# A change to a kernel

A Trainium2 kernel in Tile. Each change is traced through the code before it is run; then its result is given, and at the end why.

## The inputs

From the reference program:

~~~python
D_MODEL = 1024
BATCH = 1
SEQ = 512
DEPTH = 2
N_A_LAYERS = DEPTH // 2
N_B_LAYERS = DEPTH - N_A_LAYERS
CONV_WIDTH = 31
HEAD_DIM = 64
N_HEADS = D_MODEL // HEAD_DIM
N_KV_HEADS = N_HEADS // 4
GROUP = N_HEADS // N_KV_HEADS
WINDOW = 128
BLOCK = 128
N_BUCKETS = 32
MAX_DISTANCE = 128
D_FF = -(-8 * D_MODEL // (3 * 256)) * 256
EPS = 1e-6
NEG_INF = -1e30
kernel_name = "yoco_conformer_swa_sink_hybrid"
_drawn_inputs = setup_inputs
def setup_inputs(seed: int = 0) -> dict:
    key = jax.random.key(seed)
    ks = jax.random.split(key, 24)
    f32 = jnp.float32
    D, HD, KVD = D_MODEL, N_HEADS * HEAD_DIM, N_KV_HEADS * HEAD_DIM
    nrm = lambda k, shape, scale: jax.random.normal(k, shape, f32) * scale
    gain = lambda k, shape: 1.0 + 0.05 * jax.random.normal(k, shape, f32)
    return {
        "x": jax.random.normal(ks[0], (BATCH, SEQ, D), f32),
        "norm_mix": gain(ks[1], (DEPTH, D)),
        "norm_ffn": gain(ks[2], (DEPTH, D)),
        "conv_w_pw1": nrm(ks[3], (N_A_LAYERS, D, 2 * D), D ** -0.5),
        "conv_b_pw1": nrm(ks[4], (N_A_LAYERS, 2 * D), 0.02),
        "conv_w_dw": nrm(ks[5], (N_A_LAYERS, CONV_WIDTH, D), CONV_WIDTH ** -0.5),
        "conv_b_dw": nrm(ks[6], (N_A_LAYERS, D), 0.02),
        "conv_ln_g": gain(ks[7], (N_A_LAYERS, D)),
        "conv_ln_b": nrm(ks[8], (N_A_LAYERS, D), 0.02),
        "conv_w_pw2": nrm(ks[9], (N_A_LAYERS, D, D), D ** -0.5),
        "conv_b_pw2": nrm(ks[10], (N_A_LAYERS, D), 0.02),
        "norm_kv": gain(ks[11], (D,)),
        "w_kv": nrm(ks[12], (D, 2 * KVD), D ** -0.5),
        "w_q": nrm(ks[13], (N_B_LAYERS, D, HD), D ** -0.5),
        "w_o": nrm(ks[14], (N_B_LAYERS, HD, D), HD ** -0.5),
        "sinks": nrm(ks[15], (N_B_LAYERS, N_HEADS), 0.5),
        "rel_bias": nrm(ks[16], (N_BUCKETS, N_HEADS), 0.5),
        "ffn_w_up": nrm(ks[17], (DEPTH, D, 2 * D_FF), D ** -0.5),
        "ffn_w_down": nrm(ks[18], (DEPTH, D_FF, D), D_FF ** -0.5),
        "norm_final": gain(ks[19], (D,)),
    }
def setup_inputs(seed=0):
    import zlib
    import numpy as np
    out = dict(_drawn_inputs(seed))
    spreads = {}
    factors = {'conv_b_pw1': 3.659, 'conv_ln_b': 4.162, 'norm_kv': 4.739, 'sinks': 8.0}
    for name, (base, spread) in spreads.items():
        noise = np.random.default_rng([zlib.crc32(name.encode()), seed]).standard_normal(out[name].shape)
        drawn = base * np.exp(spread * noise) if base else spread * noise
        out[name] = __import__('jax').numpy.asarray(drawn.astype(out[name].dtype))
    for name, factor in factors.items():
        out[name] = (out[name] * factor).astype(out[name].dtype)
    return out
~~~

## The kernel

This version passes the check below. Parts that the changes do not touch are left out, as marked.

~~~python
from contextlib import ExitStack, nullcontext
from itertools import chain
import numpy as np
import concourse.bass as bass
import concourse.tile as tile
from concourse import mybir
from concourse.masks import make_identity
from concourse._compat import with_exitstack
F32 = mybir.dt.float32
F32R = mybir.dt.float32r
AF = mybir.ActivationFunctionType
ALU = mybir.AluOpType
PSUM = bass.MemoryType.PSUM
DRAM = bass.MemoryType.DRAM
P = 128
D = 1024
S = 512
FF = 2816
KT = D // P
FT = FF // P
TAPS = 31
PAD = TAPS - 1
NH = 16
HD = 64
NBLK = S // P
BAND = 2 * P
NBUCKET = 32
EPS = 1e-6
NEG = -1e30
N_WARM = 6
HALVES0 = ((0, 3), (3, 11))
GROUPS0 = ((3, 7), (7, 11))
FIRST11 = (4, 5, 6, 7)
FIRST = [(4, "A11"), (3, "A12"), (4, "A12"), (5, "A11"), (8, "A12"), (5, "A12"),
         (6, "A11"), (7, "A11"), (9, "A12"), (6, "A12"), (10, "A12"), (7, "A12")]
N_MID = 2
LAST = FT // 2 - 1
STEPS1 = [("two", 0), ("up", 2), ("low", 0)]
TWO = [(p, a) for a in ("A11", "A12", "S4") for p in range(2)] + [(p, a) for p in range(2) for a in ("S1", "S2", "S3", "A22")]
for _p in range(3, LAST, 2):
    STEPS1 += [("up", _p), ("up", _p + 1), ("low", _p - 1)]
N_POOL = ((13, 13, 12, 12), (17, 15, 15, 15))
Q_HEADS = [g * 8 + s * 4 + j for g in range(2) for j in range(4) for s in range(2)]
HEAD_COLS = np.concatenate([np.arange(h * HD, (h + 1) * HD) for h in Q_HEADS])
PARAM_COLS = {}
_c = 0
# ... lines 47 to 51 left out
SEVEN = ("A11 B11", "S1 T1", "S2 T2", "A12 B21", "S3 T3", "S4 B22", "A22 T4")
def ups(pair):
    return [("up", 0, pair, half, which) for half in range(2) for which in range(2)]
SUMS = {"S1": ("A21", "A22"), "S2": ("A11", "S1"), "S3": ("A21", "A11"), "S4": ("A12", "S2")}
def blocks_of(kind, pair):
    return [(kind, pair, n.split()[0]) for n in SEVEN]
def part2_products(group):
    steps, held = [], []
    for pair in range(*group):
        names = [n.split()[0] for n in SEVEN]
        names = ["A11", "S1", "S2", "S4", "S3", "A22"][pair in FIRST11:]
        steps += [(pair, names[0])] + held
        held = [(pair, names.pop())]
# ... lines 65 to 68 left out
def chunk_plan():
    plan = []
    def pw2():
        for g in range(2):
            for kp in range(KT // 2):
                plan.append(("pw2", kp, g))
    def downs(lo, hi):
        for g in range(2):
            for kp in range(lo, hi):
                plan.append(("down", 0, kp, g))
    for part in range(2):
        pw2()
        for pair in range(*HALVES0[0]):
            plan.extend(ups(pair))
        if part == 0:
            plan.extend(("up0", *step) for step in FIRST[:N_MID])
        downs(*HALVES0[0])
        if part == 0:
            plan.extend(("up0", *step) for step in FIRST[N_MID:])
    for group in GROUPS0:
        plan.extend(("up0", *step) for step in part2_products(group))
        downs(*group)
    for part in range(2):
        for half in range(2):
            plan.append(("kv", part, half))
    for quarter in range(4):
        for half in range(2):
            plan.append(("q", half, quarter))
    for part in range(2):
        for g in range(2):
            for kp in range(2):
                plan.append(("o", part * 2 + kp, g))
    for kind, pair in STEPS1:
        plan.extend([("up", *step) for step in TWO] if kind == "two" else blocks_of(kind, pair))
    for g in range(2):
        plan.append(("down", 1, LAST, g))
    return plan
PLAN = chunk_plan()
NATIVE = {i for i in range(PLAN.index(("up", 0, 1, 0, 0)))}
UNITS = [c[:2] for c in PLAN if is_block(c) and c[2] == "S1"]
EARLY = (0, sum(u[0] == "up0" for u in UNITS), 9)
BLOCKS = [u + (f"A{a}",) for a in (11, 12, 21, 22) for u in UNITS]
CHUNKS = [("pw1", w * KT + ct) for ct in range(1, KT) for w in range(2)] + [
    c for c in dict.fromkeys(PLAN) if not is_block(c)] + BLOCKS
CHUNK_AT = {c: i for i, c in enumerate(CHUNKS)}
def lay_weights(w):
    out = np.empty((len(CHUNKS), P, 1024), np.float32)
    q = w["w_q"][0][:, HEAD_COLS]
    o = w["w_o"][0][HEAD_COLS, :]
    for i, c in enumerate(CHUNKS):
        if c[0] == "pw1":
            t = w["conv_w_pw1"][0][:, c[1] * P:(c[1] + 1) * P].reshape(KT, P, P)
# ... lines 121 to 172 left out
def hybrid_trunk(ctx: ExitStack, tc: tile.TileContext, xT, W, prm_in, wdw_in, sinks, relb, onehot, fin, lead, out):
    nc = tc.nc
    cpool = ctx.enter_context(tc.tile_pool(name="const", bufs=1))
    quads = ctx.enter_context(tc.tile_pool(name="quads", bufs=11))
    wpool = ctx.enter_context(tc.tile_pool(name="wts", bufs=4))
    tmp = ctx.enter_context(tc.tile_pool(name="tmp", bufs=5))
    small = ctx.enter_context(tc.tile_pool(name="small", bufs=4))
    ps = ctx.enter_context(tc.tile_pool(name="ps", bufs=8, space=PSUM))
    dpool = ctx.enter_context(tc.tile_pool(name="dram", bufs=1, space=DRAM))
    ctr = [0]
    def uid(s):
        ctr[0] += 1
        return f"{s}{ctr[0]}"
    def bank():
        return ps.tile([P, 512], F32, tag="bank", name=uid("bank"))
    def quad(dt=F32R):
        return quads.tile([P, 4, 512], dt, tag="quad", name=uid("quad"))
    def temp():
        return tmp.tile([P, 512], F32, tag="tmp", name=uid("tmp"))
    def f32(ap):
        return ap.bitcast(F32)
    stream = {"dma": 0, "split": 0, "use": 0}
    raws, splits = {}, {}
    DMA_AHEAD, SPLIT_AHEAD = 9, 3
    lo_engine = [nc.vector]
    biased = [None]
    latest = []
    summed, added, preparing, share, loaded, pooled, withheld = {}, set(), [iter(())], [0, 0], [], [None], []
    def is_sum(c):
        return is_block(c) and c[2][0] == "S"
    def chunk(c, name=None):
        if name is not None:
            c = c[:2] + (name,)
        if not is_sum(c):
            return W[CHUNK_AT[c]]
        assert c in added
        return summed[c]
    def load(upto):
        while stream["dma"] < min(len(PLAN), upto):
            i = stream["dma"]
            r = wpool.tile([P, 1024], F32, tag="raw", name=uid("raw"), bufs=6)
            loaded[:] = [nc.sync.dma_start(r, chunk(PLAN[i])).ins]
            raws[i] = r
            stream["dma"] += 1
    def pool_op(op):
        pooled[0] = op.ins
        return op
    def copy_sums(name, lo, hi):
        i = CHUNK_AT[UNITS[lo] + (SUMS[name][0],)]
        t = dpool.tile([P, hi - lo, 1024], F32, tag=uid("sum"), name=uid("sum"))
        for k in range(lo, hi):
            summed[UNITS[k] + (name,)] = t[:, k - lo]
        return nc.sync.dma_start(t, W[i:i + hi - lo].rearrange("u p c -> p u c")).ins
    def prepare():
        todo = []
        for r in range(len(UNITS) + 2):
            todo += [UNITS[u] + (s,) for s, u in (("S1", r), ("S3", r - 1), ("S2", r - 1), ("S4", r - 2))
                     if 0 <= u < len(UNITS)]
        for n, c in enumerate(todo):
            for ahead in todo[n + 6:n + 7]:
                if ahead not in summed:
                    with tc.issue_after(loaded[0]):
                        copy_sums(ahead[2], UNITS.index(ahead[:2]), UNITS.index(ahead[:2]) + 1)
            with tc.issue_after(pooled[0]):
                nc.gpsimd.dma_start(summed[c], chunk(c, SUMS[c[2]][1]), accum_op=ALU.add, max_dma_last_dim=4096)
            added.add(c)
            yield
    def split_weights(hi, lo, src):
        on_act = nc.scalar.copy(hi, src).ins
        with tc.issue_after(biased[0]) if biased[0] else nullcontext():
            latest[:] = [on_act, lo_engine[0].tensor_sub(lo, src, f32(hi)).ins]
    def advance():
        u = stream["use"]
        share[1] += share[0]
        while share[1] >= 1 and not withheld:
            share[1] -= 1
            next(preparing[0], None)
        load(u + DMA_AHEAD)
        while stream["split"] < min(len(PLAN), u + SPLIT_AHEAD):
            i = stream["split"]
            stream["split"] += 1
            if i in NATIVE:
                splits[i] = (raws.pop(i), None)
                continue
            hi = wpool.tile([P, 1024], F32R, tag="whi", name=uid("whi"))
            lo = wpool.tile([P, 1024], F32R, tag="wlo", name=uid("wlo"))
            splits[i] = (hi, lo)
# ... lines 260 to 267 left out
    def job(gen, *points):
        jobs.append([gen, points, 0])
    def due_at(points, g):
        for (g0, n0), (g1, n1) in zip(points, points[1:]):
            if g <= g1:
                return n0 + (n1 - n0) * (g - g0) / (g1 - g0)
        return 1 << 30
    def pace():
        g = seen[0] = seen[0] + 1
        for j in list(jobs):
            while j[2] < due_at(j[1], g):
                j[2] += 1
                if next(j[0], "end") == "end":
                    jobs.remove(j)
                    break
    def tick(n):
        while n > 0 and background:
            if next(background[0], "end") == "end":
# ... lines 286 to 288 left out
    def flush():
        for j in jobs:
            for _ in j[0]:
# ... lines 292 to 295 left out
    def get(*key):
# ... lines 297 to 307 left out
        return tuple(w and w.rearrange("p (a b) -> p a b", **sh) for w in (hi, lo))
    stamp = [None]
    def mm3(out, w, x, start, stop, **kw):
        if w[1] is None:
            stamp[0] = nc.tensor.matmul(out, w[0], x, start=start, stop=stop).ins
# ... lines 313 to 315 left out
        stamp[0] = nc.tensor.matmul(out, w[1], x[0], start=False, stop=stop, **kw).ins
    class Act:
        def __init__(self, n, w=512):
            self.per = 2048 // w
            self.q = [tuple(quads.tile([P, self.per, w], F32R, tag="quad", name=uid("quad")) for _ in range(2))
                      for _ in range(-(-n // self.per))]
# ... lines 322 to 324 left out
    class Pairs:
        def __init__(self, n, w=512):
            self.per = 1024 // w
            self.q = [quads.tile([P, self.per, 2, w], F32R, tag="quad", name=uid("quad")) for _ in range(-(-n // self.per))]
# ... lines 329 to 333 left out
    def mm2(out, w, x, start, stop):
        first, second = (w[0], x, out), (w[1], x[:, 0, :], out[:, 0, :])
        if stop:
            first, second = second, first
        nc.tensor.matmul(first[2], first[0], first[1], start=start, stop=False)
        nc.tensor.matmul(second[2], second[0], second[1], start=False, stop=stop)
    ALL = slice(0, S)
    HALF = (slice(0, 256), slice(256, 512))
# ... lines 342 to 345 left out
    w1 = [None] + [quads.tile([P, 2, KT, P], F32, tag="quad", name=uid("w1")) for _ in range(1, KT)]
    both = [wpool.tile([P, 1024], F32, tag="raw", name=uid("both"), bufs=6) for _ in range(KT // 2)]
# ... lines 348 to 382 left out
    for _ in range(N_WARM):
# ... lines 384 to 387 left out
    nc.gpsimd.memset(mean_m, 1.0 / D)
    mhalf = cpool.tile([P, 4], F32, tag="mhalf", name="mhalf")
    nc.gpsimd.memset(mhalf, -0.5)
    def col(name, i):
        c = PARAM_COLS[name] + i
        return prm[:, c:c + 1]
    class Rms:
        def __init__(self, bc, tok=ALL, eng=nc.gpsimd):
            self.acc = None
            self.bc, self.tok, self.w = bc, tok, tok.stop - tok.start
            self.eng = eng
            self.stage = 0
        def add(self, t):
            sq = temp()[:, 0:self.w]
            self.squared = nc.scalar.square(sq, t).ins
            if self.acc is None:
                self.acc = sq
            else:
                op = self.eng.tensor_add(sq, self.acc, sq)
                if self.eng is nc.gpsimd:
                    pool_op(op)
                self.acc = sq
        def step1(self):
            if self.stage:
                return
            self.stage = 1
            n = self.w // P
            st = bank()
            for i in range(n):
                mm = nc.tensor.matmul(st[:, i:i + 1], self.acc[:, i * P:(i + 1) * P], ones_c, start=i == 0, stop=i == n - 1)
            ms = small.tile([P, 4], F32, tag="ms", name=uid("ms"))
            nc.vector.tensor_scalar(ms[:, 0:n], st[:, 0:n], 1.0 / D, EPS, op0=ALU.mult, op1=ALU.add)
            self.rs = small.tile([P, 4], F32, tag="rs", name=uid("rs"))
            pool_op(nc.gpsimd.tensor_tensor(self.rs[:, 0:n], ms[:, 0:n], mhalf[:, 0:n], op=ALU.pow))
            self.diag = temp()[:, 0:self.w]
            if n == 4:
                nc.vector.tensor_mul(self.diag.rearrange("p (n q) -> p n q", n=n),
                                     ident.unsqueeze(1).to_broadcast([P, n, P]),
                                     self.rs.unsqueeze(2).to_broadcast([P, n, P]))
            else:
                for i in range(n):
                    self.turned = nc.scalar.mul(self.diag[:, i * P:(i + 1) * P], ident, self.rs[:, i:i + 1]).ins
            return mm.ins
        def step2(self):
            self.step1()
            if self.stage == 2:
                return self.bc[:, self.tok]
            self.stage = 2
            nc.scalar.copy(self.bc[:, self.tok], self.spread())
            return self.bc[:, self.tok]
        def spread(self):
            self.step1()
            pb = bank()[:, 0:self.w]
            self.spread_mm = nc.tensor.matmul(pb, ones_m, self.diag, start=True, stop=True).ins
            return pb
    def new_bc():
        return tmp.tile([P, 512], F32, tag="rsbc", name=uid("rsbc"), bufs=2)
    def split_scaled(dst, src, g):
        nc.scalar.mul(dst[0], src, g)
        return nc.vector.scalar_tensor_tensor(dst[1], src, g, f32(dst[0]), op0=ALU.mult, op1=ALU.subtract)
    def split(dst, src, negative=False):
        if negative:
            nc.scalar.mul(dst[0], src, -1.0)
            nc.vector.scalar_tensor_tensor(dst[1], src, -1.0, f32(dst[0]), op0=ALU.mult, op1=ALU.subtract)
# ... lines 452 to 456 left out
    def accs(w):
        if w == 512:
            return [bank() for _ in range(4)]
# ... lines 460 to 464 left out
    def down_group(keys, act_of, banks, on_step=None, on_m=None):
        nk = len(keys)
        w = banks[0].shape[-1]
        for ci, (key, kts) in enumerate(keys):
# ... lines 469 to 485 left out
    held = []
# ... lines 487 to 490 left out
    def ffn_part(layer, part, xg, tok, rms, on_h=None, twin=False, plain=None, mid=None):
        lo, hi = HALVES0[part]
        hid = ffn_up(layer, lo, hi, xg, tok, rms, twin, plain)
# ... lines 494 to 496 left out
        for g in range(2):
            if w == 256:
                full = [bank().rearrange("p (a s) -> p a s", a=2) for _ in range(2)]
# ... lines 500 to 504 left out
            if w == 256:
                rs_bc = rms.step2().unsqueeze(1).to_broadcast([P, 2, w])
                for e, b in enumerate(full):
                    into = hT[:, g * 4 + 2 * e:g * 4 + 2 * e + 2, tok]
                    held.append((b, rs_bc, into))
# ... lines 510 to 517 left out
    def ffn_up(layer, lo, hi, xg, tok, rms, twin=False, plain=None):
        w = tok.stop - tok.start
        hid = (Pairs if twin else Act)(2 * (hi - lo), w)
        def evac(pair, banks):
            rs_bc = rms.step2()
            if twin:
                t1, t2 = temp(), temp()
                for which, t in enumerate((t1, t2)):
# ... lines 526 to 557 left out
        for pair in range(lo, hi):
# ... lines 559 to 630 left out
            t1 = self.pool.tile([P, 1024], F32, tag="sum", name=uid("t1"), bufs=1).rearrange("p (k s) -> p k s", k=4)
# ... lines 632 to 637 left out
                both = quads.tile([P, 2, 4, 256], F32R, tag="quad", name=uid("rows"))
# ... lines 639 to 654 left out
    class SevenPair:
        def __init__(self, kind, pair, rows, c, early=None, apart=False):
            self.kind, self.pair, self.rows, self.c, self.early, self.apart = kind, pair, rows, c, early or {}, apart
            self.p1 = self.early.get("A11")
            self.chains = {}
        def take(self, a):
            c11, c12, c21, c22 = (self.c[:, m, s] for m in range(2) for s in range(2))
            chain = "w" if self.apart and a == "S4" else CHAINS[a][0]
            first = chain not in self.chains
            if first:
                self.chains[chain] = new_chain()
            r = self.chains[chain]
            product((self.kind, self.pair, a), self.rows.block[PARTNER[a]], r, first)
            if a == "A11":
                if "A12" in self.early:
                    nc.vector.tensor_add(c11, r, self.early["A12"])
                else:
                    nc.scalar.copy(c11, r)
            elif a == "S1" and self.p1 is not None:
                nc.scalar.copy(c11, self.early["A12"])
                nc.vector.scalar_tensor_tensor(c22, r, -1.0, self.p1, op0=ALU.mult, op1=ALU.subtract)
# ... lines 676 to 685 left out
            elif a == "A12":
                nc.vector.tensor_add(c11, r, c11)
# ... lines 688 to 693 left out
            elif a == "A22" and self.p1 is not None:
                nc.vector.scalar_tensor_tensor(c21, r, -1.0, self.p1, op0=ALU.mult, op1=ALU.subtract)
            elif a == "A22":
                nc.scalar.mul(c21, r, -1.0)
        def gates(self):
            c = self.c
            rs_bc = self.rows.rms.step2().rearrange("p (s q) -> p s q", s=2)
            for m in range(2):
# ... lines 702 to 704 left out
                if self.kind == "up0":
                    nc.vector.tensor_mul(c[:, m, :, 1, :], c[:, m, :, 1, :], rs_bc)
                pool_op(nc.gpsimd.tensor_mul(gate, gate, c[:, m, :, 1, :]))
            return c
    def seven_pair(kind, pair, rows, c, between=None):
# ... lines 710 to 716 left out
    def forms_of(c, pool, odd):
        f = c.rearrange("p m s w q -> p (m s w) q")
        hi = quads.tile([P, 8, 256], F32R, tag="quad", name=uid("fhi"))
        if odd:
            lo = pool.tile([P, 8, 256], F32R, tag="form", name=uid("flo"), bufs=1)
        else:
            lo = quads.tile([P, 8, 256], F32R, tag="quad", name=uid("flo"))
        for t, a, b in (("T1", "B11", "B12"), ("T3", "B22", "B12"), ("T2", "B22", "T1"), ("T4", "T2", "B21")):
            pool_op((nc.gpsimd.tensor_add if t == "T2" else nc.gpsimd.tensor_sub)(f[:, FORM[t]], f[:, FORM[a]], f[:, FORM[b]]))
# ... lines 726 to 728 left out
    CHAINS = {"A11": ("x", 0, 0), "S1": ("z", 1, 1), "S2": ("x", 0, 1), "A12": ("y", 0, 0), "S3": ("x", 1, 1),
# ... lines 730 to 732 left out
    def low_pairs(pair, forms, rs):
        chains = {}
        for name in SEVEN:
# ... lines 736 to 738 left out
            first = chain not in chains
            if first:
                chains[chain] = [bank() for _ in range(2)]
            for t, out in enumerate(chains[chain]):
                for e in range(2):
                    xh, xl = (f[:, FORM[b], t * P:(t + 1) * P] for f in forms[e])
                    ws = slice(e * 512, (e + 1) * 512)
                    for i, (x, w) in enumerate(((xh, whi), (xh, wlo), (xl, whi))):
                        nc.tensor.matmul(out, x, w[:, ws], start=first and e == 0 and i == 0, stop=e == 1 and i == 2,
                                         skip_group_check=True)
                to, scale = rows_of(g, 2 * s + t), (rs[1] if g else rs[0])[:, 2 * s + t:2 * s + t + 1]
                src = out.rearrange("p (i c) -> p i c", i=4)
                nc.vector.scalar_tensor_tensor(to, src, scale, to, op0=ALU.mult, op1=ALU.add)
    xg = [q[:, i, :] for q in (quad(F32), quad(F32)) for i in range(4)]
# ... lines 753 to 757 left out
    raw = [x[:, HALF[1]] for x in xg]
    for i in range(KT):
        nc.vector.tensor_scalar(raw[i], x_first[i], col("mix0", i), None, op0=ALU.mult)
    rms0 = Rms(new_bc(), HALF[0])
    rms1 = Rms(None, HALF[1])
    def norm_x(rms, tok, pb=None):
        pb = rms.spread() if pb is None else pb
        for i in range(KT):
            src = h[i][:, tok] if tok.start else x_first[i]
            nc.vector.scalar_tensor_tensor(xg[i][:, tok], src, col("mix0", i), pb,
                                           op0=ALU.mult, op1=ALU.mult)
        return pb
    kept = ExitStack()
    keep = kept.enter_context(tc.tile_pool(name="keep", bufs=4))
    with tc.tile_pool(name="conv", bufs=2) as cv:
        a_pad = [cv.tile([P, PAD + S], F32, tag=f"apad{ct}", name=uid("apad"), bufs=1) for ct in range(KT)]
        for a in a_pad:
            nc.gpsimd.memset(a[:, 0:PAD], 0.0)
        class Pw1:
            def __init__(self, hf, ct, x=None, mid=None, turn=False, mids=()):
                tok = HALF[hf]
                self.ct, self.tok = ct, tok
                self.pb = bank()
                self.last = []
                if turn:
# ... lines 783 to 786 left out
                    self.last = [mm.ins, mm.ins]
                    return
                for w in range(2):
                    with tc.issue_after(mid()) if w and mid else nullcontext():
                        for k in range(KT):
                            after = None
                            if mids and k == KT // 2:
                                with tc.issue_after(mm.ins):
                                    after = mids[w]()
                            with tc.issue_after(after) if after else nullcontext():
                                mm = nc.tensor.matmul(self.pb[:, w * W2:(w + 1) * W2], w1_of(ct, w, k),
                                                      x[k] if x else xg[k][:, tok], start=k == 0, stop=k == KT - 1)
                    self.last.append(mm.ins)
            def gate(self, rs_bc=None):
# ... lines 801 to 803 left out
                if rs_bc is None:
                    self.sig = nc.scalar.activation(sig, pb[:, W2:2 * W2], AF.Sigmoid, bias=col("b1", KT + ct)).ins
# ... lines 806 to 809 left out
                nc.vector.scalar_tensor_tensor(dst, lin, col("b1", ct), sig, op0=ALU.add, op1=ALU.mult)
        class Half:
            def __init__(self, hf, after=()):
                self.hf, self.after, self.last = hf, after, ()
                self.y = quads.tile([P, KT, W2], F32, tag="quad", name=uid("y"))
                self.shift = None
                self.st = None
                self.n_steps = sum(TAPS - n + 1 for n in N_POOL[hf]) + KT + 10
            def taps(self, ct, c):
# ... lines 819 to 825 left out
                for i in range(nd):
                    while pi * nd < n_pool * (i + 1):
                        j = nd + pi
                        pr = cv.tile([P, W2], F32, tag="pr", name=uid("pr"), bufs=8)
                        if acc is None:
                            on_act = nc.scalar.activation(pr, a[:, j:j + W2], AF.Identity, scale=tap(j), bias=col("bdw", ct))
                        else:
                            on_act = nc.scalar.mul(pr, a[:, j:j + W2], tap(j))
                            on_pool = pool_op(nc.gpsimd.tensor_add(pr, acc, pr))
# ... lines 835 to 837 left out
                    if i == 0 and ct < 4:
                        nc.vector.tensor_scalar(c, src, tap(i), None, op0=ALU.mult)
                    else:
                        on_dve = nc.vector.scalar_tensor_tensor(yt if i == nd - 1 else c, src, tap(i),
                                                                c if i else self.shift, op0=ALU.mult, op1=ALU.add)
                    yield
                self.last = on_act.ins, on_dve.ins, on_pool.ins
                pool_op(nc.gpsimd.tensor_add(yt, yt, acc))
            def conv(self):
                for p in range(0, KT, 2):
                    c = bank()
                    pair = [self.taps(p + e, c[:, e * W2:(e + 1) * W2]) for e in range(2)]
                    while pair:
                        with ExitStack() as st:
                            for ins in (*self.after, *latest):
                                st.enter_context(tc.issue_after(ins))
                            pair = [g for g in pair if next(g, "end") != "end"]
# ... lines 855 to 859 left out
            def squares(self, p):
                self.sq = []
                for ct in (2 * p, 2 * p + 1):
# ... lines 863 to 865 left out
                    sq = cv.tile([P, W2], F32, tag="sq", name=uid("sq"), bufs=2)
                    nc.scalar.square(sq, yt)
                    self.sq.append(sq)
            def adds(self, p):
                yy = cv.tile([P, W2], F32, tag="yy", name=uid("yy"), bufs=1)
# ... lines 871 to 873 left out
            def sums(self, p):
                if self.st is None:
                    self.st = bank()
                if self.hf and p < KT // 2 - 1:
                    for f, t in enumerate(self.added):
                        mm = nc.tensor.matmul(self.st[:, f * W2:(f + 1) * W2], ones_m, t,
                                              start=p == 0 and f == 0, stop=False)
                    return mm.ins
                for e in range(2):
                    ct = 2 * p + e
                    for f, t in enumerate((self.y[:, ct, :], self.sq[e])):
                        mm = nc.tensor.matmul(self.st[:, f * W2:(f + 1) * W2], ones_m, t,
                                              start=ct == 0 and f == 0, stop=ct == KT - 1 and f == 1)
                return mm.ins
            def scales_a(self):
                row = temp()
                self.copied = nc.scalar.copy(row, self.st).ins
# ... lines 891 to 919 left out
                    zz = quads.tile([P, KT, W2], F32, tag="quad", name=uid("z"))
# ... lines 921 to 929 left out
            def background(self):
# ... lines 931 to 941 left out
                withheld.append(True)
                for n, (_, f) in enumerate(due):
                    with tc.issue_after(stamp[0]):
                        f()
                    for _ in range((4, 1)[n]):
                        yield
                with tc.issue_after(stamp[0]):
# ... lines 949 to 951 left out
                withheld.clear()
# ... lines 953 to 955 left out
                with tc.issue_after(stamp[0]):
                    self.spread()
                yield from self.rows(True)
        def pw2(z, nxt):
            for g in range(2):
                banks = accs(W2)
                down_group([(("pw2", kp, g), 2 * kp) for kp in range(KT // 2)], lambda kt: z[kt], banks)
                for m in range(4):
                    i = g * 4 + m
                    t = h[i][:, nxt.tok]
                    nc.vector.scalar_tensor_tensor(t, banks[m], col("b2", i), t, op0=ALU.add, op1=ALU.add)
                    nxt.on_h(i)
        sk = cpool.tile([P, NH], F32, tag="sk", name="sk")
        lhs = cv.tile([NBUCKET + 1, NH], F32, tag="lhs", name="lhs", bufs=1)
        oh = cv.tile([NBUCKET + 1, 3 * P], F32, tag="oh", name="oh", bufs=1)
        fs = cv.tile([NH, 3 * P], F32, tag="fs", name="fs", bufs=1)
        fd = dpool.tile([P, NH, 3 * P], F32, tag="fd", name="fd")
        def table_in():
            nc.sync.dma_start(sk, sinks.to_broadcast([P, NH]))
            nc.sync.dma_start(lhs[0:NBUCKET, :], relb)
            behind = nc.sync.dma_start(oh, onehot).ins
            for name in SUMS:
                with tc.issue_after(behind):
                    behind = copy_sums(name, *EARLY[0:2])
            nc.gpsimd.memset(lhs[NBUCKET:NBUCKET + 1, :], NEG)
        def table():
# ... lines 982 to 985 left out
            behind = nc.sync.dma_start(fd.rearrange("q h k -> h q k"), fs.unsqueeze(1).to_broadcast([NH, P, 3 * P])).ins
            for name in SUMS:
                with tc.issue_after(behind):
                    behind = copy_sums(name, *EARLY[1:3])
        h0 = Half(0)
        n_taps = sum(TAPS - n + 1 for n in N_POOL[0])
        taps = h0.conv()
        for i in range(KT):
            rms0.add(x_first[i])
        first = [Pw1(0, 0, raw, turn=True)]
        pb0 = []
        def spread0():
            pb0.append(rms0.spread())
            return rms0.spread_mm
        with tc.issue_after(first[0].last[1]):
            first.append(Pw1(0, 1, raw, mids=(rms0.step1, spread0)))
        norm_x(rms0, HALF[0], pb0[0])
        nc.scalar.copy(rms0.bc[:, HALF[0]], pb0[0])
        for p in first:
            p.gate(rms0.bc[:, HALF[0]])
        for i in range(KT):
            rms1.add(h[i][:, HALF[1]])
        projs = [(0, ct) for ct in range(N_RAW, KT)] + [(1, ct) for ct in range(KT)]
        follow = {2: [rms1.step1, table_in], 4: [lambda: norm_x(rms1, HALF[1]), h0.shift_rows], 6: [table]}
        for p, at_ in enumerate((5, 7, 9, 10)):
            follow.setdefault(at_, []).append(lambda p=p: h0.squares(p))
            follow.setdefault(at_ + 1, []).append(lambda p=p: h0.sums(p))
        follow[11] = [h0.scales_a]
        done, early, late = 0, 0, None
        for at_, (hf, ct) in enumerate(projs):
            if at_ == 13:
                with tc.issue_after(proj.last[1]):
                    spread = h0.spread()
            with tc.issue_after(spread) if at_ == 13 else nullcontext():
                proj = Pw1(hf, ct, mid=(lambda: h0.sums(3)) if at_ == 11 else None)
            if late is not None:
                with tc.issue_after(proj.last[0]):
# ... lines 1023 to 1028 left out
            while done < n_taps * min(1, (at_ + 1) / 11):
                next(taps, None)
                done += 1
            for f in follow.get(at_, ()):
                with tc.issue_after(last_sig) if f is table else nullcontext(), tc.issue_after(proj.last[1 if f == h0.scales_a or at_ < 11 else 0]):
                    f()
            if at_ == 10:
                h1 = Half(1, h0.last)
                second = h1.background()
            if at_ >= 10:
                with ExitStack() as st:
                    for ins in (gated, h0.copied if at_ == 11 else None, h0.varied if at_ == 11 else None, h0.spreads if at_ >= 12 else None):
                        if ins is None:
                            continue
                        st.enter_context(tc.issue_after(ins))
                    for _ in range(N_EARLY[at_ - 10]):
                        next(second)
                        early += 1
            if at_ == 11:
                h0.scales_b()
        for i, _ in enumerate(h0.rows(False)):
            if i < KT - 1:
                next(second)
                early += 1
        with tc.issue_after(h0.silu):
            late.gate()
        h1.after = [h0.silu]
        base = seen[0]
        job(second, (base, 0), (base + 8, 17), (base + 13, 20), (base + 20, 27), (base + 24, 30), (base + 30, 36), (base + 36, 40),
            (base + 39, 43), (base + 40, 44), (base + 41, 44), (base + 42, 45), (base + 43, 46), (base + 45, 48), (base + 46, 49),
            (base + 50, h1.n_steps - early))
        x0 = {"ffn0": Pairs(KT)}
        plain = quads.tile([P, KT, W2], F32, tag="quad", name=uid("plain"))
        bc0 = new_bc()
        n0 = Next(("ffn0",), x0, bc0, HALF[0], nc.vector, plain)
        pw2(h0.z, n0)
        preparing[0], share[0] = prepare(), 0.5
        first, chains = {}, {}
        def early_products(steps):
            for pair, a in steps:
                pace()
                if held:
                    let_go()
                begins = pair not in chains
                r = chains.setdefault(pair, new_chain() if begins else None)
                k0 = 4 * (a == "A12")
                product(("up0", pair, a), [[x0["ffn0"][k0 + k][e][:, HALF[0]] for k in range(4)] for e in range(2)], r, begins, pace)
                nc.scalar.copy(first[pair][a], r)
        def mid():
            room = [q[:, n, :] for q in (quad(F32), quad(F32)) for n in range(4)]
            room[4:4] = [keep.tile([P, 512], F32, tag="c11", name=uid("c11")) for _ in range(4)]
            room = [t.rearrange("p (a s) -> p a s", a=2) for t in room]
            first.update((pair, {"A12": room[n]}) for n, pair in enumerate(range(*HALVES0[1])))
            for n, pair in enumerate(FIRST11):
                first[pair]["A11"] = room[8 + n]
            early_products(FIRST[:N_MID])
        ffn_part(0, 0, x0["ffn0"], HALF[0], n0.rms, plain=plain, mid=mid)
        for _ in range(2):
            let_go()
        early_products(FIRST[N_MID:])
        flush()
    bias = {}
    def read_bias(gp, jp):
        bias[gp, jp] = at.tile([P, 4, BAND], F32, tag="bias", name=uid("bias"), bufs=3)
        for g in range(2):
            yield
# ... lines 1095 to 1098 left out
    class Rows0:
        rms = None
# ... lines 1101 to 1106 left out
        def sums(self):
            for i in range(KT):
                with tc.issue_after(n1.rms.turned), tc.issue_after(latest[0]):
# ... lines 1110 to 1112 left out
            t1 = wpool.tile([P, 4, 256], F32, tag="raw", name=uid("t1"), bufs=6)
            for n, (name, t, f, a, b) in enumerate((
                    ("T1", t1, nc.vector.tensor_sub, b11, b12), ("T2", b11, nc.vector.tensor_add, b22, t1),
                    ("T3", b12, nc.vector.tensor_sub, b22, b12), ("T4", b21, nc.vector.tensor_sub, b11, b21))):
                with tc.issue_after(latest[1]):
                    f(t, a, b)
                yield
                if n == 3:
                    self.block[name] = self.block["B12"]
                    for q in range(2):
                        room = x0["ffn0"].q[q][:, :, :, HALF[1]]
                        split([room[:, :, e] for e in range(2)], t[:, 2 * q:2 * q + 2])
                    yield
                    return
                both = z0.tile([P, 2, 4, 256], F32R, tag="z0", name=uid("rows"), bufs=4)
                self.block[name] = [[both[:, e, k] for k in range(4)] for e in range(2)]
                split([both[:, e] for e in range(2)], t, name == "T2")
                yield
    part2 = ExitStack()
    z0 = part2.enter_context(tc.tile_pool(name="part2", bufs=4))
    plain1 = z0.tile([P, KT, W2], F32, tag="z0", name=uid("plain1"), bufs=4)
    n1 = Next(("ffn0",), x0, bc0, HALF[1], nc.vector)
    base = seen[0]
    rows0 = Rows0(x0["ffn0"], plain, plain1)
    rows0.rms = rows0
    job(rows0.sums(), (base + 10, 0), (base + 14, 8), (base + 17, 10), (base + 20, 12), (base + 23, 14), (base + 26, 15), (base + 29, 17))
    pw2(h1.z, n1)
    ffn_part(0, 0, x0["ffn0"], HALF[1], n1.rms, twin=True)
    nxt = Next(("kv", "mix1"))
    share[0] = 0.45
    for group in GROUPS0:
        lo0, hi0 = group
        last = hi0 == HALVES0[1][1]
        hid0, open_pairs = [], {}
        left = [n for n, _ in part2_products(group)]
        for pair, a in part2_products(group):
            if pair not in open_pairs:
                if pair % 2:
                    c = quads.tile([P, 2, 2, 2, 256], F32, tag="quad", name=uid("up"))
                else:
                    c = z0.tile([P, 2, 2, 2, 256], F32, tag="z0", name=uid("up"), bufs=4)
                open_pairs[pair] = SevenPair("up0", pair, rows0, c, first.get(pair))
# ... lines 1155 to 1160 left out
            if 2 * (pair - lo0) == len(hid0):
                if pair == hi0 - 1:
                    q = quad()
                    two = q[:, 0:2], q[:, 2:4]
                else:
                    two = quad(), quad()
# ... lines 1167 to 1170 left out
        if last:
            part2.close()
            kept.close()
            attn = ExitStack()
            at = attn.enter_context(tc.tile_pool(name="attn", bufs=2))
            job(chain(*(read_bias(*b) for b in ((0, 0), (0, 1), (1, 0)))), (seen[0], 0), (seen[0] + 7, 7))
            share[0] = 0.6
# ... lines 1178 to 1184 left out
    if True:
        x, rms = nxt.x, nxt.rms
        background.append(nxt.later())
        rate[0] = 2
        share[0] = 1.2
        xkv = x["kv"]
        kq = quads.tile([P, 2, 512], F32, tag="quad", name="kq")
        vq = quads.tile([P, 4, 2, 2, HD], F32, tag="quad", name=uid("vq"))
        kb = [bank() for _ in range(2)]
# ... lines 1194 to 1200 left out
        rms.step1()
        vb = [bank() for _ in range(4)]
        for half in range(2):
# ... lines 1204 to 1210 left out
            if half == 0:
                rs_bc = rms.step2()
                rs = rms.rs
# ... lines 1214 to 1217 left out
        for n in range(4):
            nc.vector.tensor_scalar(vq[:, n].rearrange("p a g c -> p (a g c)"), vb[n][:, 0:256], rs[:, n:n + 1], None,
                                    op0=ALU.mult)
        qs, os_ = {}, {}
        def query(gp, jp, on_step=None):
            qs[gp, jp] = None
            banks = [bank() for _ in range(2)]
            for half in range(2):
# ... lines 1226 to 1229 left out
                for n, (k, m) in enumerate(order):
                    sl = slice(m * P, (m + 1) * P)
                    mm3(banks[m], (whi[:, k, sl], wlo[:, k, sl]), xq[half * 4 + k], half == 0 and k == 0, half == 1 and k == 3)
                    if n % 4 == 3:
                        if half == 1:
                            if m == 0:
                                qs[gp, jp] = quads.tile([P, 2, 512], F32, tag="quad", name=uid("qs"))
                            nc.vector.scalar_tensor_tensor(qs[gp, jp][:, m, :], banks[m], -HD ** -0.5, rs_bc,
                                                           op0=ALU.mult, op1=ALU.mult)
                        if on_step is not None and n == 7:
                            on_step()
        def pair(gp, jp, n0):
            units = []
            for n in (n0, n0 + 1):
                k0 = max(n - 1, 0) * P
                units.append((n, k0, 1 if n == 0 else 2))
# ... lines 1246 to 1249 left out
            for _ in units:
                sc = at.tile([P, 4, 1 + BAND], F32, tag="sc", name=uid("sc"), bufs=4)
                nc.gpsimd.tensor_copy(sc[:, :, 0].rearrange("p (g e) -> p g e", g=2), sinks4)
                scs.append(sc)
                m4s.append(small.tile([P, 4], F32, tag="m4", name=uid("m4")))
                all_pbs.append([bank().rearrange("p (a b) -> p a b", a=2) for _ in range(2)])
            mm = nc.tensor.matmul(all_pbs[0][1][0:1, 0, 0:1], ones_b, ones_b, start=True, stop=True)
            for (n, k0, nk), pbs in zip(units, all_pbs):
# ... lines 1258 to 1375 left out
    share[0] = 1 / 4
    for kind, pair in STEPS1:
# ... lines 1378 to 1401 left out
        hid = quads.tile([P, 2, 2, 512], F32R, tag="quad", name=uid("hid"))
        for m in range(2):
            split([hid[:, e, m].rearrange("p (s q) -> p s q", s=2) for e in range(2)], c[:, m, :, 0, :])
        gain = quads.tile([P, 2, D], F32, tag="quad", name=uid("gain"))[:, 0]
# ... lines 1406 to 1409 left out
        with tc.issue_after(order[eng]) if eng in order else nullcontext():
            order[eng] = op().ins
    blocks, ends = [], NBLK - 1
    def piece(b, g, i0, i1):
        room, ss, _ = blocks[b]
        cols, rs = slice(i0 * P, i1 * P), nxt.rms.rs[:, b:b + 1]
        whi, wlo = whole[g]
# ... lines 1417 to 1428 left out
    def mean(b, n):
# ... lines 1430 to 1438 left out
    def weigh(b, g, eng, op):
        room = blocks[b][0]
# ... lines 1441 to 1448 left out
    for b in range(NBLK):
        blocks.append([quads.tile([P, 4, 512], F32, tag="quad", name=uid("room")),
# ... lines 1451 to 1480 left out
def kernel(**inputs):
# ... lines 1482 to 1497 left out
    args = [nc.dram_tensor(n, a.shape, mybir.dt.from_np(a.dtype), kind="ExternalInput").ap()
            for n, a in arrays.items()]
    args.append(nc.dram_tensor("out_0_dram", (S, D), F32, kind="ExternalOutput").ap())
# ... lines 1501 to 1504 left out
~~~

## The check

Each version is built for the chip and then run in the instruction-level simulator with its race detector on. The run must end, and the outputs must be finite and agree with the reference within bounds. A version can fail by a data race, a semaphore race, a deadlock, NaN or inf, wrong values, a read of memory that it has not written, or a refusal by the build. The simulator fills memory that was never written with NaN and refuses most reads of bytes that still belong to an earlier tile. Tile gives a tile its slot at its first write; tiles of one tag take their slots in the order in which the code first writes them, while other ready work may be reordered; a deadlock over slots is found when the kernel is built.

## Change 1, to the kernel above

~~~diff
--- before.py
+++ after.py
@@ -28,11 +28,11 @@
 EPS = 1e-6
 NEG = -1e30
 N_WARM = 6
-HALVES0 = ((0, 3), (3, 11))
-GROUPS0 = ((3, 7), (7, 11))
-FIRST11 = (4, 5, 6, 7)
-FIRST = [(4, "A11"), (3, "A12"), (4, "A12"), (5, "A11"), (8, "A12"), (5, "A12"),
-         (6, "A11"), (7, "A11"), (9, "A12"), (6, "A12"), (10, "A12"), (7, "A12")]
+HALVES0 = ((0, 2), (2, 11))
+GROUPS0 = ((2, 5), (5, 8), (8, 11))
+FIRST11 = tuple(range(3, 11))
+FIRST = [(3, "A11"), (2, "A12"), (4, "A11"), (3, "A12"), (5, "A11"), (4, "A12"), (6, "A11"), (5, "A12"), (7, "A11"),
+         (6, "A12"), (8, "A11"), (7, "A12"), (9, "A11"), (8, "A12"), (10, "A11"), (9, "A12"), (10, "A12")]
 N_MID = 2
 LAST = FT // 2 - 1
 STEPS1 = [("two", 0), ("up", 2), ("low", 0)]
@@ -106,7 +106,7 @@
 PLAN = chunk_plan()
 NATIVE = {i for i in range(PLAN.index(("up", 0, 1, 0, 0)))}
 UNITS = [c[:2] for c in PLAN if is_block(c) and c[2] == "S1"]
-EARLY = (0, sum(u[0] == "up0" for u in UNITS), 9)
+EARLY = (0, sum(u[0] == "up0" for u in UNITS), 10)
 BLOCKS = [u + (f"A{a}",) for a in (11, 12, 21, 22) for u in UNITS]
 CHUNKS = [("pw1", w * KT + ct) for ct in range(1, KT) for w in range(2)] + [
     c for c in dict.fromkeys(PLAN) if not is_block(c)] + BLOCKS
@@ -768,7 +768,7 @@
                                            op0=ALU.mult, op1=ALU.mult)
         return pb
     kept = ExitStack()
-    keep = kept.enter_context(tc.tile_pool(name="keep", bufs=4))
+    keep = kept.enter_context(tc.tile_pool(name="keep", bufs=5))
     with tc.tile_pool(name="conv", bufs=2) as cv:
         a_pad = [cv.tile([P, PAD + S], F32, tag=f"apad{ct}", name=uid("apad"), bufs=1) for ct in range(KT)]
         for a in a_pad:
@@ -1054,7 +1054,7 @@
             late.gate()
         h1.after = [h0.silu]
         base = seen[0]
-        job(second, (base, 0), (base + 8, 17), (base + 13, 20), (base + 20, 27), (base + 24, 30), (base + 30, 36), (base + 36, 40),
+        job(second, (base, 0), (base + 8, 17), (base + 13, 20), (base + 16, 24), (base + 20, 27), (base + 24, 31), (base + 36, 40),
             (base + 39, 43), (base + 40, 44), (base + 41, 44), (base + 42, 45), (base + 43, 46), (base + 45, 48), (base + 46, 49),
             (base + 50, h1.n_steps - early))
         x0 = {"ffn0": Pairs(KT)}
@@ -1075,12 +1075,10 @@
                 product(("up0", pair, a), [[x0["ffn0"][k0 + k][e][:, HALF[0]] for k in range(4)] for e in range(2)], r, begins, pace)
                 nc.scalar.copy(first[pair][a], r)
         def mid():
-            room = [q[:, n, :] for q in (quad(F32), quad(F32)) for n in range(4)]
-            room[4:4] = [keep.tile([P, 512], F32, tag="c11", name=uid("c11")) for _ in range(4)]
-            room = [t.rearrange("p (a s) -> p a s", a=2) for t in room]
-            first.update((pair, {"A12": room[n]}) for n, pair in enumerate(range(*HALVES0[1])))
-            for n, pair in enumerate(FIRST11):
-                first[pair]["A11"] = room[8 + n]
+            room = [q[:, n, :] for q in (quad(F32), quad(F32), quad(F32)) for n in range(4)]
+            room += [keep.tile([P, 512], F32, tag="c11", name=uid("c11")) for _ in range(5)]
+            for t, (pair, a) in zip(room, sorted(FIRST)):
+                first.setdefault(pair, {})[a] = t.rearrange("p (a s) -> p a s", a=2)
             early_products(FIRST[:N_MID])
         ffn_part(0, 0, x0["ffn0"], HALF[0], n0.rms, plain=plain, mid=mid)
         for _ in range(2):
~~~

### Trace

1. The diff, hunk by hunk.
 - Constants: `HALVES0` gives direct pairs 0–1 and split pairs 2–10. `GROUPS0` becomes three groups of three. `FIRST11` is 3..10. `FIRST` has 17 entries. This alters `PLAN`, `UNITS` and the `quad`/`z0` tile order.
 - `EARLY` ends at 10, which touches the DRAM sums.
 - Pool `keep` goes from 4 to 5 slots of 2 KiB.
 - The pacing points of job `second` change.
 - `mid()` takes three quads and five `c11` tiles, keyed by `sorted(FIRST)`.

2. Names in `mid`. `FIRST` holds A11 for 3..10 (8) and A12 for 2..10 (9), 17 in all. `room` has 12 + 5 = 17 views, so `zip` drops none. Sorted, the first is (2,A12), then (3,A11), (3,A12), and the last is (10,A12). Each view is written by `nc.scalar.copy(first[pair][a], r)` before part 2 reads it.
 Does each pair's A11 precede its A12, since they share `chains[pair]`? (3,A11) is entry 0 and (3,A12) entry 3; (10,A11) is 14 and (10,A12) 16. Pair 2 has no early A11 and takes the `tensor_add(c11, r, self.early["A12"])` branch. The accumulated values are right. At most two chains are half finished at a time, as with the old (6,A11),(7,A11).

3. `keep`: five tiles of one tag and five slots, so none waits for another. It is opened before `conv` and closed after `part2`, so nesting holds. Growth is 2 KiB per partition; the total cannot be formed, because const tiles are left out.

4. `PLAN` and `UNITS`. New positions: pw2 0–7, ups 8–15, early 16–17, downs 18–21, early 22–36, pw2 37–44, ups 45–52, downs 53–56. Group 1 has 6+5+5 = 16 products at 57–72, then downs 73–78. `up0` units number 9, so `EARLY` = (0, 9, 10), and `copy_sums` takes units 0..9 and then one more, contiguous in `BLOCKS`. `NATIVE` still finds ("up",0,1,0,0), at index 12.

5. Does `assert c in added` hold? S1 of pair 2 at 58 is loaded at u = 50 by `load(u + DMA_AHEAD)`. At 0.5 per chunk from u = 8, about 21 sums are made by then, and it is the first. S4 of pair 10 needs 40 sums by about u = 104; about 46 exist. Late in layer 1 the margin falls to a few sums, with share changes possible in unseen lines. No failure is shown.

6. The `quad` tag, 11 slots. In part 0: `x0` 4, `plain` 1, `hid` 2, h0's z 1, h1's y 1 and z 2, room quads, not all at once. The third room quad is first written at (7,A11), after the downs that end `hid`. In group 1: `x0` 4, room 3, hidden tiles 2 and then 1 (the `pair == hi0 - 1` branch gives `q[:, 0:2], q[:, 2:4]`), one odd-pair c: 11 at most. Hidden entries are 4 + 2 = 6 = 2·3. This closes.

7. The `z0` tag, 4 slots. Its tiles are `plain1`, one `both` each for T1, T2, T3, and c of even pairs. Formerly group 1 opened with pair 3, whose c is a quad. Now it opens with pair 2: `c = z0.tile(...)`. Its first write is the `tensor_add` into c11 at the very first product, A11. Question: does T3's `both` get written before that in code order?

8. The job that writes T1..T3 is `rows0.sums()`, paced by points 8 at base+14, 10 at +17, 12 at +20, 14 at +23, 15 at +26, 17 at +29. Taking eight steps for the `KT` loop, T1 uses steps 9–10, T2 11–12, T3 13–14, T4 15–16; T3's `both` is written in step 14. `due_at` gives 12 at 20, 12.67 at 21 and 13.33 at 22, so step 14 runs at count 22.

9. The count when group 1 begins. The calls in ups and downs are left out. One pace per chunk fits the printed points: the old part 1 had 8+12+6 = 26, and its T4 step at 28 came after the ups that read `x0` HALF[1], which T4 overwrites. Two per chunk would have put that overwrite at chunk 14 of 20, before those reads. At one per chunk the new part 1 gives 8+8+4 = 20, so 12 steps: T1 and T2 exist, T3 does not. Even with a pace ahead of product (2,A11), count 21 gives step 13 only, T3's subtraction.

10. The slots then. First writes of the tag in code order: `plain1`, T1, T2, c of pair 2, T3. The first four fill the pool, and T3's `both` needs one back.
 - `plain1` still feeds T3: `nc.vector.tensor_sub, b22, b12` works in that half, and `split([...], t, ...)` reads the result into `both`. Its last reader is the write that waits. (This takes b12 and b22 as the second half's blocks, as B12 and B22 are.)
 - T1 and T2 are operands of S1 and S2 for every pair through 10.
 - c of pair 2 ends only after its S3 and A22 products and its gates; S3 multiplies by T3.
 Each holder waits, directly or through pair 2, on T3's split. That is a cycle over slots.

11. Could another order break it? The tag's first writes follow code order, so T3 cannot overtake c. If T3's split came first, c would take `plain1`'s slot after that split, and nothing would cycle. So the pace count decides, and its lines are hidden; the old job's points support one per chunk.

12. T4 overwrites B12 only after part 1's ups in code order, and no group product uses B12, so that access is safe. The changed points of `second` stay increasing, and `flush()` finishes the job before `pw2(h1.z, n1)`.

13. Weighing: names, plan, sums and quads close. The z0 order is the strongest fault: pair 2's c takes the fourth slot ahead of T3, and the build would find slots waiting on each other. The uncertainty is the hidden pace count, with the 2 KiB of space and the late sums' margin behind it. The forecast is a deadlock found at build.

Verdict before the run: it deadlocks (chance of passing: 36 in 100).

### Result

The version deadlocked.

~~~text
DeadlockException: Deadlock detected!
Tile rows637_3544 (needed by I-3545, InstTensorCopy from kernel.py::453) is waiting for a slot of tag 'z0' of pool 'part2' (bufs=4); all of that tag's slots are held by plain1534_2831, rows612_3338, rows628_3449, up632_3510.
Tile whi674_3859 (needed by I-3861, InstTensorCopy from kernel.py::241) is waiting for a slot of tag 'whi' of pool 'wts' (bufs=4); all of that tag's slots are held by whi643_3582, whi649_3646, whi663_3763, whi669_3825.
Tile raw673_3857 (needed by I-3858, InstDMACopy from kernel.py::214) is waiting for a slot of tag 'raw' of pool 'wts' (bufs=6); all of that tag's slots are held by raw648_3644, raw653_3678, raw656_3714, raw662_3761, raw665_3792, raw668_3823.
If the tiles on a line above must be live at the same time, raise bufs= for their tag or give some of them another tag.
  line 1499, in kernel: with tile.TileContext(nc, schedule_with_timeline_sim=True) as tc:
~~~

## Trying a fix

Steps 8 to 10 found this: up632, pair 2's c, took the fourth z0 slot beside plain1534, rows612 and rows628 (T1, T2). rows637 is T3's tile, whose split is plain1's last reader. The whi and raw lines are likely downstream. The shortened part 1 outran the job's unchanged points.

~~~diff
--- before.py
+++ after.py
@@ -1134,5 +1134,5 @@
     rows0 = Rows0(x0["ffn0"], plain, plain1)
     rows0.rms = rows0
-    job(rows0.sums(), (base + 10, 0), (base + 14, 8), (base + 17, 10), (base + 20, 12), (base + 23, 14), (base + 26, 15), (base + 29, 17))
+    job(rows0.sums(), (base + 10, 0), (base + 14, 8), (base + 19, 14), (base + 22, 15), (base + 24, 17))
     pw2(h1.z, n1)
     ffn_part(0, 0, x0["ffn0"], HALF[1], n1.rms, twin=True)
~~~

At one pace per chunk, T3's split comes at count 19, before group 1 starts after 20. Pair 2's c then waits only for plain1, which that split frees. T4's split comes at 23, after the ups end at 16 and before product (2, A22) at 27. The first eight steps keep their counts and no space is added. Left are the hidden pacing, the 11 quads and later slot orders that this deadlock may have hidden. Chance of passing: 72 in 100.

The patched version passed the check.

The run confirms that the earlier points let the build finish and that the results agree with the reference. It was not run on a chip. The patch cures the slot cycle and keeps the whole change. It gives up only the wider spacing of steps 9 to 16 of the job. Counts 19, 23 and 27 rest partly on left-out lines, which the run does not show one by one. Later slot orders and the space also hold for this check.

## Why change 1 failed

Tiles of one tag are first written in code order, and a slot comes back only after its tile's last use; the check's text and the build's message give this rule. Before the change, T3's split at about count 22 fell inside part 1's 26 chunks, and the first group opened with odd pair 3, whose `c` is a quad. `HALVES0 = ((0, 2), (2, 11))` shortened part 1 to 20 chunks, and `GROUPS0 = ((2, 5), (5, 8), (8, 11))` opened the first group with even pair 2, so both protections went.

On a chip. The build stops while the instructions are being ordered, so no program exists and nothing reaches a chip.

The trace in hindsight. Steps 7 to 10 decided it, and the message's four holders and waiter match them.

One false number, in step 9: "its T4 step at 28". By `due_at`, count 27 gives 15 + 2/3, so step 16, T4's split, runs at 27. That is still after 26, so its argument stands. Step 4's "units 0..9" gives the bounds of `EARLY`, not the units: the first copy takes units 0 to 8 and the second takes unit 9.

The eight steps of the `KT` loop (step 8) and the one pace per chunk (step 9) rested on left-out lines. The holders support the resulting order, and so does the pass of the patched version, which moved only the job's points. Step 10's placing of b12 and b22 in `plain1` was assumed, and the stuck slot fits it.

Step 5's late margin was settled by the first message: the deadlock is raised as the `TileContext` is left, after tracing, so every `assert c in added` passed. Step 3's open total of space is settled by the patched version, which built with five `keep` slots.

To carry over. When a change shortens the stretch of code over which a paced background job runs, recount at which call the job first writes each tile of a shared tag, and check that no tile whose last use waits for that write now takes the last free slot before it.
